# A change to a kernel

A Trainium2 kernel in Tile for eight cores. Each change is traced through the code before it is run; then its result is given, and at the end why.

## The inputs

From the reference program:

~~~python
D_MODEL = 1024
BATCH = 1
SEQ = 256
DEPTH = 1
RET_HEADS = 8
RET_DK = 64
RET_DV = 128
RET_CHUNK = 128
DIFF_HEADS = 8
DIFF_DK = 64
DIFF_DV = 2 * DIFF_DK
Q_BLOCK = 128
EPS = 1e-6
RET_QK = RET_HEADS * RET_DK
RET_V = RET_HEADS * RET_DV
DIFF_QK = DIFF_HEADS * 2 * DIFF_DK
DIFF_V = DIFF_HEADS * DIFF_DV
IN_SPLITS = (RET_QK, RET_QK, RET_V, RET_V, DIFF_QK, DIFF_QK, DIFF_V, DIFF_V, D_MODEL, D_MODEL)
N_IN = 2 * RET_QK + 2 * RET_V + 2 * DIFF_QK + 2 * DIFF_V + 2 * D_MODEL
DEPTH_2 = 2
N_A = DEPTH_2 // 2
N_B = DEPTH_2 - N_A
N_HEADS = 16
HEAD_DIM = D_MODEL // N_HEADS
D_FF = 2816
CONV_WIDTH = 31
RMS_EPS = 1e-6
LN_EPS = 1e-5
HALF_STEP = 0.5
_drawn_inputs = setup_float32
def setup_float32(seed=0):
    out = dict(first_inputs(seed))
    for name, value in second_inputs(seed + 1).items():
        if name != "x":
            out[name + "_2"] = value
    return out
def setup_float32(seed=0):
    import zlib
    import numpy as np
    out = dict(_drawn_inputs(seed))
    spreads = {}
    factors = {'ret_norm_g': 8.0,
     'diff_q_norm_g': 8.0,
     'diff_k_norm_g': 8.0,
     'diff_lq1': 200.0,
     'diff_lk1': 46.352,
     'diff_lq2': 8.0,
     'diff_lk2': 8.0,
     'diff_sub_norm_g': 8.0,
     'ffn1_norm_2': 5.305,
     'mix_norm_2': 4.666,
     'ffn2_norm_2': 6.256,
     'conv_b_pw1_2': 32.222,
     'conv_b_dw_2': 22.959,
     'conv_ln_g_2': 19.764,
     'conv_ln_b_2': 39.9,
     'conv_b_pw2_2': 28.198,
     'kv_norm_2': 18.5,
     'final_norm_2': 25.778}
    for name, (base, spread) in spreads.items():
        noise = np.random.default_rng([zlib.crc32(name.encode()), seed]).standard_normal(out[name].shape)
        drawn = base * np.exp(spread * noise) if base else spread * noise
        out[name] = __import__('jax').numpy.asarray(drawn.astype(out[name].dtype))
    for name, factor in factors.items():
        out[name] = (out[name] * factor).astype(out[name].dtype)
    return out
def setup_inputs():
    return {k: jnp.asarray(v).astype(jnp.bfloat16) for k, v in setup_float32(0).items()}
~~~

## The kernel

This version passes the check below. Parts that the changes do not touch are left out, as marked.

~~~python
import math
import ml_dtypes
import numpy as np
import concourse.bass as bass
from concourse import mybir
ALL = ("core_a", "core_b", "hbm")
BF = mybir.dt.bfloat16
F16 = mybir.dt.float16
F32 = mybir.dt.float32
OP = mybir.AluOpType
AF = mybir.ActivationFunctionType
AX = mybir.AxisListType
# ... lines 13 to 34 left out
def _tables():
# ... lines 36 to 41 left out
    rtab = np.zeros((8, 128, 256), np.float16)
    btab = np.zeros((8, 128, 256), ml_dtypes.bfloat16)
# ... lines 44 to 55 left out
R_DW, R_F1, R_MIX, R_F2, R_KV, R_FIN, R_BP2, R_BDW, R_LNG, R_LNB, R_BA, R_BG = (
    0, 31, 47, 63, 79, 87, 95, 103, 104, 105, 106, 107)
NV = 108
def kernel(tc, ins, outs):
    nc = tc.nc
    out = outs[0]
    V, S, T, G = nc.vector, nc.scalar, nc.tensor, nc.gpsimd
# ... lines 63 to 71 left out
    ):
        def W(shape, dt, name):
            return wp.tile(shape, dt, name=name)
        ov_next = [0, 0]
        def O(shape, dt, name, late=0):
            size = int(np.prod(shape[1:])) * mybir.dt.size(dt)
            off = ov_next[late]
            ov_next[late] = off + (size + 31) // 32 * 32
            return ov.tile(shape, dt, name=name, offset=off)
        def psA(shape, dt=F32):
            return pp.tile(shape, dt, name="psA", tag="A", bufs=3)
        def psB(shape, dt=F32):
            return pp.tile(shape, dt, name="psB", tag="B", bufs=3)
        def psC(shape, dt=F32):
            return pp.tile(shape, dt, name="psC", tag="C", bufs=2)
        pid = nc.sync.partition_id()
# ... lines 88 to 96 left out
        def vrow(tile_, r, n, src, eng=nc.gpsimd, cols=slice(0, 128)):
            eng.dma_start(out=tile_[r:r + n, cols], in_=src)
        for off in (0, 64):
# ... lines 100 to 115 left out
        vrow(vec, R_LNB, 1, ins["conv_ln_b_2"][:, :])
        w_in = ins["w_in"]
        def wcols(tile_ap, src, off, n, mul=128):
            nc.sync.dma_start(
                out=tile_ap,
                in_=src[:, bass.ds(pid * mul + off, n)].rearrange("(k p) c -> p k c", p=128),
            )
        w_qk_r = O([128, 8, 128], BF, "w_qk_r")
        w_qkd = O([128, 8, 256], BF, "w_qkd")
        w_v = O([128, 8, 256], BF, "w_v")
        w_gt = O([128, 8, 256], BF, "w_gt")
        w_mg = O([128, 8, 256], BF, "w_mg")
# ... lines 128 to 133 left out
        rtab = W([128, 256], F16, "rtab")
        btab = W([128, 256], BF, "btab")
        nc.sync.dma_start(out=btab[:], in_=d_btab[bass.ds(pid, 1), :, :].rearrange("a p c -> p (a c)"))
        nc.sync.dma_start(out=rtab[:], in_=d_rtab[bass.ds(pid, 1), :, :].rearrange("a p c -> p (a c)"))
        xo = W([32, 1024], BF, "xo")
        for t in range(2):
            nc.sync.dma_start(out=xo[16 * t:16 * t + 16, :], in_=ins["x"][0, bass.ds(pid * 16 + 128 * t, 16), :])
        wcols(w_gt[:, :, 0:128], w_in[0], 2048, 128)
        wcols(w_gt[:, :, 128:256], w_in[0], 6144, 128)
        wcols(w_mg[:, :, 0:128], w_in[0], 7168, 128)
        wcols(w_mg[:, :, 128:256], w_in[0], 8192, 128)
        w_ro = O([128, 8, 128], BF, "w_ro")
        w_do = O([128, 8, 128], BF, "w_do")
        nc.sync.dma_start(out=w_ro[:], in_=ins["ret_w_o"][0].rearrange("(k p) c -> p k c", p=128))
        nc.sync.dma_start(out=w_do[:], in_=ins["diff_w_o"][0].rearrange("(k p) c -> p k c", p=128))
        w_out = W([128, 1024], BF, "w_out")
        nc.sync.dma_start(out=w_out[:], in_=ins["w_out"][0])
        vrow(vec, R_BA, 1, ins["conv_b_pw1_2"][:, bass.ds(pid * 128, 128)], nc.sync)
        vrow(vec, R_BG, 1, ins["conv_b_pw1_2"][:, bass.ds(pid * 128 + 1024, 128)], nc.sync)
        pending = []
        def later(dst, src):
            pending.append((dst, src))
        def release(after=None):
            if pending:
                dst, src = pending.pop(0)
                ld = nc.sync.dma_start(out=dst, in_=src)
                if after is not None:
                    tc.add_manual_dep(
# ... lines 162 to 170 stand in the diff
            wd = mk([128, 3, 1024], BF, f"wd_{nm}{i}")
# ... lines 172 to 201 stand in the diff
        sel = cst[:, 384:400]
        nc.scalar.preload_act_table_set("natural_log_exp_and_others")
        ident16 = W([128, 128], F16, "ident16")
        rev16 = W([128, 128], F16, "rev16")
        ident32 = W([128, 128], F32, "ident32")
        V.tensor_copy(ident32[:], identb)
        V.tensor_copy(ident16[:], identb)
        V.tensor_copy(rev16[:], rev)
        ones32 = W([128, 128], F32, "ones32")
        onesb = W([128, 128], BF, "onesb")
        zeros = W([128, 256], F32, "zeros")
        V.memset(ones32[:], 1.0)
        V.memset(onesb[:], 1.0)
        V.memset(zeros[:], 0.0)
        gn = W([128, 8], F32, "gn")
        vc0 = W([128, NE], F32, "vc0")
        vc = W([128, NV], F32, "vc")
        def vcol(dst, src, n):
            vps = psC([128, 128], BF)
            T.transpose(vps[:, 0:n], src[0:n, :], identb[0:n, 0:n])
            V.tensor_copy(dst[:], vps[:, 0:n])
        vcol(gn, vecn, 8)
# ... lines 224 to 245 stand in the diff
        lo = O([128, 8, 256], F16, "lo")
        for c4 in range(2):
            xp = psA([128, 4, 256], BF)
            for c in range(4):
                for t in range(2):
                    T.transpose(xp[:, c, 128 * t:128 * t + 128], xt[:, t, 128 * (4 * c4 + c):128 * (4 * c4 + c) + 128], identb)
            for c in range(4):
                k = 4 * c4 + c
                S.activation(hi[:, k, :], xp[:, c, :], AF.Copy, scale=gn[:, k:k + 1])
                V.scalar_tensor_tensor(lo[:, k, :], xp[:, c, :], gn[:, k:k + 1], hi[:, k, :], op0=OP.mult, op1=OP.subtract)
        var1 = W([128, 2], F32, "var1")
        V.tensor_scalar(var1[:], ss[:], 1.0 / 1024, 1e-6, op0=OP.mult, op1=OP.add)
        rtok = W([128, 2], F32, "rtok")
        V.tensor_copy(rtok[:], var1[:])
        rsqrt_(rtok[:], [128, 2], "x")
        epsv = W([128, 2], F32, "epsv")
        V.tensor_scalar(epsv[:], var1[:], 64e-6, None, op0=OP.mult)
        dg = W([128, 2, 128], F32, "dg")
        for t in range(2):
            V.tensor_scalar(dg[:, t, :], identb, rtok[:, t:t + 1], None, op0=OP.mult)
        ssb = psC([128, 256])
        T.matmul(ssb[:], lhsT=ones32[:], rhs=dg[:].rearrange("p t c -> p (t c)"), start=True, stop=True)
        rstd1 = W([128, 256], F32, "rstd1")
        V.tensor_copy(rstd1[:], ssb[:])
        xres = [W([128, 8, 16], F32, f"xres{t}") for t in range(2)]
        xop = psC([128, 8, 32], BF)
        for c in range(8):
            T.transpose(xop[:, c, :], xo[:, 128 * c:128 * c + 128], identb[0:32, 0:32])
        for t in range(2):
            V.tensor_copy(xres[t][:], xop[:, :, 16 * t:16 * t + 16])
# ... lines 276 to 280 left out
        lps = psC([128, 2])
        T.matmul(lps[:], lhsT=ones32[:], rhs=lp[:, 0:2], start=True, stop=True)
        S.activation(lp[:, 2:4], lps[:], AF.Exp)
        lam = W([128, 1], F32, "lam")
        V.scalar_tensor_tensor(lam[:], lp[:, 2:3], 0.2, lp[:, 3:4], op0=OP.add, op1=OP.subtract)
        gcol = W([128, 8], F32, "gcol")
        V.tensor_scalar(gcol[:, 0:1], vc0[:, R_RET:R_RET + 1], math.sqrt(128.0), None, op0=OP.mult)
        V.tensor_scalar(gcol[:, 1:2], vc0[:, R_SUB:R_SUB + 1], 0.8 * math.sqrt(128.0), None, op0=OP.mult)
        V.tensor_scalar(gcol[:, 2:3], vc0[:, R_KG:R_KG + 1], 8.0, None, op0=OP.mult)
        def proj(ps, w, cols, rhs_list):
            n = len(rhs_list) * 8
            i = 0
            for rhs in rhs_list:
                for c in range(8):
                    T.matmul(ps, lhsT=w[:, c, cols], rhs=rhs[:, c, :], start=(i == 0), stop=(i == n - 1))
                    i += 1
        full = slice(0, 128)
        qkh = W([128, 2, 256], F16, "qkh")
        qkl = W([128, 2, 256], F16, "qkl")
        zqk, rq = [], []
        for t in range(2):
            pz = psA([128, 256])
            i = 0
            for src in (hi, lo):
                for c in range(8):
                    T.matmul(pz[:], lhsT=src[:, c, 128 * t:128 * t + 128], rhs=w_qkd[:, c, :], start=(i == 0), stop=(i == 15))
                    i += 1
            sq = sp.tile([128, 4, 64], F32, name="sq")
            S.activation(sq[:].rearrange("p a b -> p (a b)"), pz[:], AF.Square)
            rr = sp.tile([128, 4], F32, name="rr")
            V.tensor_reduce(rr[:], sq[:], axis=AX.X, op=OP.add)
            V.tensor_scalar(rr[:], rr[:], epsv[:, t:t + 1], None, op0=OP.add)
            rsqrt_(rr[:], [128, 4], "q")
            zn = sp.tile([128, 4, 64], F32, name="zn")
            V.tensor_tensor(zn[:], pz[:].rearrange("p (a b) -> p a b", b=64), rr[:].unsqueeze(2).to_broadcast([128, 4, 64]), op=OP.mult)
            pzt = psB([128, 2, 128])
            for j in range(2):
                T.transpose(pzt[:, j, :], zn[:, 2 * j:2 * j + 2, :].rearrange("p a b -> p (a b)"), ident32[:])
            cols = slice(128 * t, 128 * t + 128)
            for j, g_ in enumerate((vc0[:, R_QG:R_QG + 1], gcol[:, 2:3])):
                S.activation(qkh[:, j, cols], pzt[:, j, :], AF.Copy, scale=g_)
                V.scalar_tensor_tensor(qkl[:, j, cols], pzt[:, j, :], g_, qkh[:, j, cols], op0=OP.mult, op1=OP.subtract)
        pr = psA([128, 256])
        proj(pr[:], w_qk_r, full, [hi])
        qr = W([64, 256], F16, "qr")
        kr = W([64, 256], F16, "kr")
        V.tensor_tensor(qr[:], pr[0:64, :], rstd1[0:64, :], op=OP.mult)
        V.tensor_tensor(kr[:], pr[64:128, :], rstd1[64:128, :], op=OP.mult)
        vv = W([128, 2, 256], F16, "vv")
        for t in range(2):
            pv = psA([128, 256])
# ... lines 332 to 337 stand in the diff
            for j in range(2):
                pg = psA([128, 256])
                proj(pg[:], w_, slice(128 * j, 128 * j + 128), [hi])
                gg = sp.tile([128, 256], F32, name="gg")
                V.tensor_tensor(gg[:], pg[:], rstd1[:], op=OP.mult)
                tg = sp.tile([128, 256], F32, name="tg")
                V.tensor_scalar(tg[:], gg[:], -80.0, None, op0=OP.max)
                S.activation(tg[:], tg[:], AF.Exp, scale=-1.0)
                S.activation(tg[:], tg[:], AF.Ln, bias=1.0)
                if dst is sg:
                    S.activation(tg[:], tg[:], AF.Exp, scale=-1.0)
# ... lines 349 to 354 stand in the diff
        for j in range(31):
            G.tensor_scalar(diag[:, j, :], identb, vc[:, R_DW + j:R_DW + j + 1], 0.5, op0=OP.mult, op1=OP.mult)
        shared = []
        def X(shape, dt, name):
            t = W(shape, dt, name)
            shared.append(t)
            return t
        ago = [X([128, 8, 256], F16, f"ago{t}") for t in range(2)]
        NK = 7
        rsb2 = [[[X([128, 512], F16, f"rsb{i}_{t}_{h}") for h in range(2)] for t in range(2)] for i in range(2)]
        agb2 = [[X([128, 8, 128], F16, f"agb{i}_{t}") for t in range(2)] for i in range(2)]
        rst2 = [[X([128, 8, 16], F32, f"rst{i}_{t}") for t in range(2)] for i in range(2)]
        rsb = [rsb2[i % 2] for i in range(NK)]
        agb = [agb2[i % 2] for i in range(NK)]
        rst = [rst2[i % 2] for i in range(NK)]
        agk = [X([128, 8, 128], F16, f"agk{t}") for t in range(2)]
        lnb = [X([128, 8, 2], F32, f"lnb{t}") for t in range(2)]
# ... lines 372 to 398 stand in the diff
                def gained(j, hs):
# ... lines 400 to 497 stand in the diff
                    for c in range(8):
                        T.matmul(py[:, j, :], lhsT=w[:, c, :], rhs=ago[t][:, c, 128 * j:128 * j + 128], start=(c == 0), stop=(c == 7))
                mm = sp.tile([128, 2, 128], F32, name="mm")
# ... lines 501 to 576 stand in the diff
                    for c in range(8):
# ... lines 578 to 606 stand in the diff
                    for b in range(nb):
# ... lines 608 to 648 stand in the diff
                for c in range(8):
                    eng = nc.sync if c % 2 == 0 else nc.scalar
                    eng.dma_start(
# ... lines 652 to 654 stand in the diff
~~~

## The check

Each version is built for the chip and then run in the instruction-level simulator with its race detector on. The run must end, and the outputs must be finite and agree with the reference within bounds. A version can fail by a data race, a semaphore race, a deadlock, NaN or inf, wrong values, a read of memory that it has not written, or a refusal by the build. The simulator fills memory that was never written with NaN and refuses most reads of bytes that still belong to an earlier tile. Tile gives a tile its slot at its first write; tiles of one tag take their slots in the order in which the code first writes them, while other ready work may be reordered; a deadlock over slots is found when the kernel is built.

## Change 1, to the kernel above

~~~diff
--- before.py
+++ after.py
@@ -162,9 +162,9 @@
                         ld.ins,
                         after.ins.name,
                         mybir.DependencyInfo(mybir.DependencyClass.Sync, mybir.DependencyReason.DATA),
-                        reason="load behind an exchange",
+                        reason="load in a gap between exchanges",
                     )
-        def load_ffn(nm, i, n0=0):
+        def load_ffn(nm, i):
             mk = (lambda *a: O(*a, late=1)) if i else W
             wg = mk([128, 8, 352], BF, f"wg_{nm}{i}")
             wu = mk([128, 8, 352], BF, f"wu_{nm}{i}")
@@ -172,30 +172,30 @@
             for w_, src in ((wg, ins[f"{nm}_w_gate_2"]), (wu, ins[f"{nm}_w_up_2"])):
                 for k in range(2):
                     later(w_[:, 4 * k:4 * k + 4, :], src[i, 512 * k:512 * k + 512, :].rearrange("(k p) c -> p k c", p=128))
-            later(wd[:, 0:2, :], ins[f"{nm}_w_down_2"][i, 0:256, :].rearrange("(k p) c -> p k c", p=128))
+            for k in range(2):
+                later(wd[:, k, :], ins[f"{nm}_w_down_2"][i, 128 * k:128 * k + 128, :])
             later(wd[0:96, 2, :], ins[f"{nm}_w_down_2"][i, 256:352, :])
-            for _ in range(n0):
-                release()
             return wg, wu, wd
+        def latercols(dst, src, off, n):
+            for k in range(2):
+                rows = slice(512 * k, 512 * k + 512)
+                sl_ = src[rows, :] if off is None else src[rows, bass.ds(pid * n + off, n)]
+                later(dst[:, 4 * k:4 * k + 4, :], sl_.rearrange("(k p) c -> p k c", p=128))
         wf = {}
-        wf["ffn1", 0] = load_ffn("ffn1", 0, 4)
-        def latercols(dst, src, off, n):
-            later(dst, src[:, bass.ds(pid * n + off, n)].rearrange("(k p) c -> p k c", p=128))
+        wf["ffn1", 0] = load_ffn("ffn1", 0)
         w_pa = W([128, 8, 128], BF, "w_pa")
         w_pg = W([128, 8, 128], BF, "w_pg")
-        latercols(w_pa[:], ins["conv_w_pw1_2"][0], 0, 128)
-        latercols(w_pg[:], ins["conv_w_pw1_2"][0], 1024, 128)
+        latercols(w_pa, ins["conv_w_pw1_2"][0], 0, 128)
+        latercols(w_pg, ins["conv_w_pw1_2"][0], 1024, 128)
         w_p2 = W([128, 1024], BF, "w_p2")
         later(w_p2[:], ins["conv_w_pw2_2"][0])
+        while pending:
+            release()
         wf["ffn2", 0] = load_ffn("ffn2", 0)
         w_k = W([128, 8, 128], BF, "w_k")
         w_vv = W([128, 8, 128], BF, "w_vv")
-        latercols(w_k[:], ins["w_kv_2"], 0, 128)
-        latercols(w_vv[:], ins["w_kv_2"], 1024, 128)
         w_q = W([128, 8, 128], BF, "w_q")
-        later(w_q[:], ins["attn_w_q_2"][0].rearrange("(k p) c -> p k c", p=128))
         w_ao = W([128, 1024], BF, "w_ao")
-        later(w_ao[:], ins["attn_w_o_2"][0])
         identb = cst[:, 0:128]
         rev = cst[:, 128:256]
         maskr = cst[:, 256:384]
@@ -224,22 +224,30 @@
         def col(r, n=1):
             return vc[:, r:r + n]
         I32 = mybir.dt.int32
-        def rsqrt_(v, shape, tag):
+        def rsqrt_steps(v, shape, tag):
             y = sp.tile(shape, F32, name="rsy" + tag)
             h = sp.tile(shape, F32, name="rsh" + tag)
             a = sp.tile(shape, F32, name="rsa" + tag)
             V.tensor_scalar(a[:].bitcast(I32), v.bitcast(I32), 1, None, op0=OP.logical_shift_right)
+            V.tensor_scalar(h[:], v, -0.5, None, op0=OP.mult)
+            yield
             V.tensor_scalar(y[:].bitcast(I32), a[:].bitcast(I32), -1.0, float(0x5F3759DF), op0=OP.mult, op1=OP.add)
-            V.tensor_scalar(h[:], v, -0.5, None, op0=OP.mult)
+            yield
             for it in range(2):
                 if shape[1] == 1:
                     V.scalar_tensor_tensor(a[:], y[:], h[:], y[:], op0=OP.mult, op1=OP.mult)
                 else:
                     V.tensor_tensor(a[:], y[:], y[:], op=OP.mult)
+                    yield
                     V.tensor_tensor(a[:], a[:], h[:], op=OP.mult)
+                yield
                 V.scalar_tensor_tensor(y[:] if it == 0 else v, a[:], 1.5, y[:], op0=OP.add, op1=OP.mult)
+                yield
+        def rsqrt_(v, shape, tag):
+            for _ in rsqrt_steps(v, shape, tag):
+                pass
         ss = W([128, 2], F32, "ss")
-        junk = W([128, 1024], BF, "junk")
+        junk = O([128, 1024], BF, "junk")
         for t in range(2):
             V.scalar_tensor_tensor(junk[:], xt[:, t, :], 1.0, xt[:, t, :], op0=OP.mult, op1=OP.mult, accum_out=ss[:, t:t + 1])
         hi = O([128, 8, 256], F16, "hi")
@@ -332,6 +340,39 @@
             for c in range(8):
                 T.matmul(pv[:], lhsT=hi[:, c, 128 * t:128 * t + 128], rhs=w_v[:, c, :], start=(c == 0), stop=(c == 7))
             S.activation(vv[:, t, :], pv[:], AF.Copy, scale=rtok[:, t:t + 1])
+        def scores1(t):
+            kw = 128 * (t + 1)
+            q0 = 128 * t
+            pe = sp.tile([128, 2, 256], F16, name="pe")
+            sums = sp.tile([128, 2], F32, name="sums")
+            nm = sp.tile([128, 2], F32, name="nm")
+            for j in range(2):
+                rows = slice(64 * j, 64 * j + 64)
+                s_ = psB([128, 256])
+                T.matmul(s_[:, 0:kw], lhsT=identb, rhs=btab[:, 256 - kw:256], start=True, stop=False)
+                for n_, (a_, b_) in enumerate(((qkh, qkh), (qkl, qkh), (qkh, qkl))):
+                    T.matmul(s_[:, 0:kw], lhsT=a_[rows, 0, q0:q0 + 128], rhs=b_[rows, 1, 0:kw], start=False, stop=(n_ == 2))
+                V.tensor_reduce(nm[:, j:j + 1], s_[:, 0:kw], axis=AX.X, op=OP.max, negate=True)
+                S.activation(pe[:, j, 0:kw], s_[:, 0:kw], AF.Exp, bias=nm[:, j:j + 1], accum_out=sums[:, j:j + 1])
+            rc = sp.tile([128, 2], F32, name="rc")
+            V.reciprocal(rc[:], sums[:])
+            V.tensor_tensor(rc[:, 1:2], rc[:, 1:2], lam[:], op=OP.mult)
+            t2 = sp.tile([128, 256], F32, name="t2")
+            V.tensor_scalar(t2[:, 0:kw], pe[:, 1, 0:kw], rc[:, 1:2], None, op0=OP.mult)
+            aa = sp.tile([128, 256], F16, name="aa")
+            V.scalar_tensor_tensor(aa[:, 0:kw], pe[:, 0, 0:kw], rc[:, 0:1], t2[:, 0:kw], op0=OP.mult, op1=OP.subtract)
+            aT = sp.tile([128, 2, 128], F16, name="aT")
+            pt = psC([128, 2, 128], F16)
+            for b in range(t + 1):
+                T.transpose(pt[:, b, :], aa[:, 128 * b:128 * b + 128], ident16[:])
+            V.tensor_copy(aT[:, 0:t + 1, :], pt[:, 0:t + 1, :])
+            sc = sp.tile([128, 2, 128], F16, name="sc")
+            psc = psB([128, 2, 128])
+            for b in range(t + 1):
+                T.matmul(psc[:, b, :], lhsT=kr[:, 128 * b:128 * b + 128], rhs=qr[:, q0:q0 + 128], start=True, stop=True)
+            V.tensor_tensor(sc[:, 0:t + 1, :], psc[:, 0:t + 1, :], rtab[:, 256 - kw:256].rearrange("p (b n) -> p b n", n=128), op=OP.mult)
+            return aT, sc
+        sat = [scores1(t) for t in range(2)]
         sg = W([128, 2, 256], F32, "sg")
         mgs = W([128, 2, 256], F32, "mgs")
         for w_, dst in ((w_gt, sg), (w_mg, mgs)):
@@ -349,6 +390,28 @@
                     V.tensor_tensor(sg[:, j, :], tg[:], gg[:], op=OP.mult)
                 else:
                     S.activation(mgs[:, j, :], tg[:], AF.Exp, scale=-1.0)
+        last_exp = []
+        def values1(t, aT, sc):
+            q0 = 128 * t
+            po = psA([128, 2, 128])
+            for b in range(t + 1):
+                T.matmul(po[:, 0, :], lhsT=vv[:, b, 0:128], rhs=sc[:, b, :], start=(b == 0), stop=(b == t))
+            for b in range(t + 1):
+                T.matmul(po[:, 1, :], lhsT=vv[:, b, 128:256], rhs=aT[:, b, :], start=(b == 0), stop=(b == t))
+            o2 = sp.tile([128, 2, 128], BF, name="o2")
+            S.activation(o2[:], po[:], AF.Square)
+            pn = psC([128, 2, 128])
+            T.matmul(pn[:].rearrange("p a b -> p (a b)"), lhsT=onesb[:], rhs=o2[:].rearrange("p a b -> p (a b)"), start=True, stop=True)
+            rn = sp.tile([128, 2, 128], F32, name="rn")
+            V.tensor_scalar(rn[:], pn[:], 128e-6, None, op0=OP.add)
+            S.activation(rn[:], rn[:], AF.Ln)
+            last_exp.append(S.activation(rn[:], rn[:], AF.Exp, scale=-0.5))
+            V.tensor_tensor(rn[:], rn[:], sg[:, :, q0:q0 + 128], op=OP.mult)
+            o16 = sp.tile([128, 2, 128], F16, name="o16")
+            for j in range(2):
+                V.scalar_tensor_tensor(o16[:, j, :], po[:, j, :], gcol[:, j:j + 1], rn[:, j, :], op0=OP.mult, op1=OP.mult)
+            return o16
+        o16s = [values1(t, *sat[t]) for t in range(2)]
         vcol(vc, vec, NV)
         V.tensor_scalar(gcol[:, 3:4], col(R_BG), 0.5, None, op0=OP.mult)
         diag = W([128, 31, 128], BF, "diag")
@@ -372,27 +435,22 @@
         nsem = 2 + 4 * 2 * NK + 2 + 2
         with tc.collective(replica_groups=GROUPS, shared_outs=[s[:] for s in shared], sems=nsem) as cc:
             sem_i = [0]
-            def xchg(dst, src, loads=1, **pat):
+            def xchg(dst, src, **pat):
                 s = cc.sems[sem_i[0]]
                 sem_i[0] += 1
                 inc = cc.remote_dma_broadcast_einops(dst[:], src, remote_sem=s, **pat)
-                trig = cc.last_trigger
                 cc.wait_inc(s, inc, acquire=[dst[:]])
-                for _ in range(loads):
-                    release(trig)
-            def reduce_stage(i, t, lhs_list, scale, gains, bias=False):
-                n = len(lhs_list)
-                pds = [psB([128, 512]) for _ in range(2)]
-                for j, (lh, rw) in enumerate(lhs_list):
-                    for hh in range(2):
-                        T.matmul(pds[hh][:], lhsT=lh, rhs=rw[:, 512 * hh:512 * hh + 512], start=(j == 0), stop=(j == n - 1))
-                for hh in range(2):
-                    part = sp.tile([128, 512], F16, name=f"part{hh}")
-                    S.activation(part[:, 0:256], pds[hh][:, 0:256], AF.Copy)
-                    V.tensor_copy(part[:, 256:512], pds[hh][:, 256:512])
-                    xchg(rsb[i][t][hh], part[:], loads=hh, rearrange="R (S p) f -> S (R p) f")
-                if bias:
-                    V.tensor_tensor(xres[t][:], xres[t][:], col(R_BP2, 8).unsqueeze(2).to_broadcast([128, 8, 16]), op=OP.add)
+            for t in range(2):
+                xchg(ago[t], o16s[t][:].rearrange("p a b -> p (a b)"), repeat="R p f -> S p R f")
+            ld = nc.scalar.preload_act_table_set("silu_and_others")
+            for e_ in last_exp:
+                tc.add_manual_dep(
+                    ld.ins,
+                    e_.ins.name,
+                    mybir.DependencyInfo(mybir.DependencyClass.Sync, mybir.DependencyReason.DATA),
+                    reason="table set after the last exp",
+                )
+            def reduce_steps(i, t, scale, gains, bias=False):
                 sm = psC([128, 9, 16])
                 s2 = sp.tile([128, 8, 16], BF, name="s2")
                 xgs = [sp.tile([128, 8, 16], F16, name=f"xg{j}") for j in range(len(gains))]
@@ -400,98 +458,94 @@
                     gr = gains[j][0]
                     n_ = hs.stop - hs.start
                     V.tensor_tensor(xgs[j][:, hs, :], xres[t][:, hs, :], vc[:, gr + hs.start:gr + hs.stop].unsqueeze(2).to_broadcast([128, n_, 16]), op=OP.mult)
+                if bias:
+                    V.tensor_tensor(xres[t][:], xres[t][:], col(R_BP2, 8).unsqueeze(2).to_broadcast([128, 8, 16]), op=OP.add)
                 for hh in range(2):
                     hs = slice(4 * hh, 4 * hh + 4)
                     rb = rsb[i][t][hh]
                     for c in range(4):
                         T.matmul(sm[:, 4 * hh + c, :], lhsT=rb[:, 128 * c:128 * c + 128], rhs=sel, start=True, stop=True)
-                    V.scalar_tensor_tensor(xres[t][:, hs, :], sm[:, hs, :], scale, xres[t][:, hs, :], op0=OP.mult, op1=OP.add)
+                    r_ = V.scalar_tensor_tensor(xres[t][:, hs, :], sm[:, hs, :], scale, xres[t][:, hs, :], op0=OP.mult, op1=OP.add)
+                    if hh == 0:
+                        release(r_)
                     gained(0, hs)
                     S.activation(s2[:, hs, :], xres[t][:, hs, :], AF.Square)
+                    if hh == 0:
+                        yield
                 xchg(gains[0][1], xgs[0][:].rearrange("p a b -> p (a b)"), repeat="R p f -> S p R f")
+                yield
                 for c in range(8):
                     T.matmul(sm[:, 8, :], lhsT=onesb[:], rhs=s2[:, c, :], start=(c == 0), stop=(c == 7))
+                yield
                 rv = sp.tile([128, 16], F32, name="rv")
                 V.tensor_scalar(rv[:], sm[:, 8, :], 1.0 / 1024, 1e-6, op0=OP.mult, op1=OP.add)
-                rsqrt_(rv[:], [128, 16], "k")
+                yield
+                yield from rsqrt_steps(rv[:], [128, 16], "k")
                 xchg(rst[i][t], rv[:], repeat="R p f -> S p R f")
                 for j in range(1, len(gains)):
                     gained(j, slice(0, 8))
                     xchg(gains[j][1], xgs[j][:].rearrange("p a b -> p (a b)"), repeat="R p f -> S p R f")
+                yield
+            def down_steps(i, t, lhs_list):
+                n = len(lhs_list)
+                pds = [psB([128, 512]) for _ in range(2)]
+                for j, (lh, rw) in enumerate(lhs_list):
+                    for hh in range(2):
+                        mm_ = T.matmul(pds[hh][:], lhsT=lh, rhs=rw[:, 512 * hh:512 * hh + 512], start=(j == 0), stop=(j == n - 1))
+                yield
+                for hh in range(2):
+                    part = sp.tile([128, 512], F16, name=f"part{hh}")
+                    S.activation(part[:, 0:288], pds[hh][:, 0:288], AF.Copy)
+                    V.tensor_copy(part[:, 288:512], pds[hh][:, 288:512])
+                    xchg(rsb[i][t][hh], part[:], rearrange="R (S p) f -> S (R p) f")
+                    if hh == 0:
+                        release(mm_)
+                    yield
             def chunk(ag, c):
                 return ag[:, :, 16 * c:16 * c + 16]
             def rstd(i, t):
                 return rst[i][t][:].rearrange("p a b -> p (a b)")
             def rstd2(i, t, p=128):
                 return rst[i][t][0:p].rearrange("p a b -> p (a b)").unsqueeze(1).to_broadcast([p, 2, 128])
-            def ffn(nm, li, i, t, ag, gains):
+            def ffn_steps(nm, li, i, t, ag):
                 wg, wu, wd = wf[nm, li]
                 hid = sp.tile([128, 3, 128], F16, name="hid")
-                lhs = []
-                for m in range(3):
-                    mw = 128 if m < 2 else 96
-                    pg = psA([128, 2, 128])
+                pgs, gus = {}, {}
+                mws = (128, 128, 96)
+                def mm(m):
+                    mw = mws[m]
+                    pg = pgs[m] = psA([128, 2, 128])
                     for j, w in enumerate((wg, wu)):
                         for c in range(8):
                             T.matmul(pg[0:mw, j, :], lhsT=w[:, c, 128 * m:128 * m + mw], rhs=chunk(ag, c), start=(c == 0), stop=(c == 7))
-                    gu = sp.tile([128, 2, 128], F32, name="gu")
-                    V.tensor_tensor(gu[0:mw], pg[0:mw], rstd2(i - 1, t, mw), op=OP.mult)
-                    sl = sp.tile([128, 128], F32, name="sl")
+                def act(m):
+                    mw = mws[m]
+                    gu = gus[m] = sp.tile([128, 2, 128], F32, name="gu")
+                    V.tensor_tensor(gu[0:mw], pgs[m][0:mw], rstd2(i - 1, t, mw), op=OP.mult)
+                    sl = gus[m, "s"] = sp.tile([128, 128], F32, name="sl")
                     S.activation(sl[0:mw, :], gu[0:mw, 0, :], AF.Silu)
-                    V.tensor_tensor(hid[0:mw, m, :], sl[0:mw, :], gu[0:mw, 1, :], op=OP.mult)
-                    lhs.append((hid[0:mw, m, :], wd[0:mw, m, :]))
-                reduce_stage(i, t, lhs, 0.5, gains)
-            last_exp = []
-            def block1(t):
-                kw = 128 * (t + 1)
-                q0 = 128 * t
-                pe = sp.tile([128, 2, 256], F16, name="pe")
-                sums = sp.tile([128, 2], F32, name="sums")
-                nm = sp.tile([128, 2], F32, name="nm")
-                for j in range(2):
-                    rows = slice(64 * j, 64 * j + 64)
-                    s_ = psB([128, 256])
-                    T.matmul(s_[:, 0:kw], lhsT=identb, rhs=btab[:, 256 - kw:256], start=True, stop=False)
-                    for n_, (a_, b_) in enumerate(((qkh, qkh), (qkl, qkh), (qkh, qkl))):
-                        T.matmul(s_[:, 0:kw], lhsT=a_[rows, 0, q0:q0 + 128], rhs=b_[rows, 1, 0:kw], start=False, stop=(n_ == 2))
-                    V.tensor_reduce(nm[:, j:j + 1], s_[:, 0:kw], axis=AX.X, op=OP.max, negate=True)
-                    S.activation(pe[:, j, 0:kw], s_[:, 0:kw], AF.Exp, bias=nm[:, j:j + 1], accum_out=sums[:, j:j + 1])
-                rc = sp.tile([128, 2], F32, name="rc")
-                V.reciprocal(rc[:], sums[:])
-                V.tensor_tensor(rc[:, 1:2], rc[:, 1:2], lam[:], op=OP.mult)
-                t2 = sp.tile([128, 256], F32, name="t2")
-                V.tensor_scalar(t2[:, 0:kw], pe[:, 1, 0:kw], rc[:, 1:2], None, op0=OP.mult)
-                aa = sp.tile([128, 256], F16, name="aa")
-                V.scalar_tensor_tensor(aa[:, 0:kw], pe[:, 0, 0:kw], rc[:, 0:1], t2[:, 0:kw], op0=OP.mult, op1=OP.subtract)
-                aT = sp.tile([128, 2, 128], F16, name="aT")
-                pt = psC([128, 2, 128], F16)
-                for b in range(t + 1):
-                    T.transpose(pt[:, b, :], aa[:, 128 * b:128 * b + 128], ident16[:])
-                V.tensor_copy(aT[:, 0:t + 1, :], pt[:, 0:t + 1, :])
-                sc = sp.tile([128, 2, 128], F16, name="sc")
-                psc = psB([128, 2, 128])
-                for b in range(t + 1):
-                    T.matmul(psc[:, b, :], lhsT=kr[:, 128 * b:128 * b + 128], rhs=qr[:, q0:q0 + 128], start=True, stop=True)
-                V.tensor_tensor(sc[:, 0:t + 1, :], psc[:, 0:t + 1, :], rtab[:, 256 - kw:256].rearrange("p (b n) -> p b n", n=128), op=OP.mult)
-                po = psA([128, 2, 128])
-                for b in range(t + 1):
-                    T.matmul(po[:, 0, :], lhsT=vv[:, b, 0:128], rhs=sc[:, b, :], start=(b == 0), stop=(b == t))
-                for b in range(t + 1):
-                    T.matmul(po[:, 1, :], lhsT=vv[:, b, 128:256], rhs=aT[:, b, :], start=(b == 0), stop=(b == t))
-                o2 = sp.tile([128, 2, 128], BF, name="o2")
-                S.activation(o2[:], po[:], AF.Square)
-                pn = psC([128, 2, 128])
-                T.matmul(pn[:].rearrange("p a b -> p (a b)"), lhsT=onesb[:], rhs=o2[:].rearrange("p a b -> p (a b)"), start=True, stop=True)
-                rn = sp.tile([128, 2, 128], F32, name="rn")
-                V.tensor_scalar(rn[:], pn[:], 128e-6, None, op0=OP.add)
-                S.activation(rn[:], rn[:], AF.Ln)
-                last_exp.append(S.activation(rn[:], rn[:], AF.Exp, scale=-0.5))
-                V.tensor_tensor(rn[:], rn[:], sg[:, :, q0:q0 + 128], op=OP.mult)
-                o16 = sp.tile([128, 2, 128], F16, name="o16")
-                for j in range(2):
-                    V.scalar_tensor_tensor(o16[:, j, :], po[:, j, :], gcol[:, j:j + 1], rn[:, j, :], op0=OP.mult, op1=OP.mult)
-                xchg(ago[t], o16[:].rearrange("p a b -> p (a b)"), repeat="R p f -> S p R f")
-            def block1b(t):
+                def hidden(m):
+                    mw = mws[m]
+                    V.tensor_tensor(hid[0:mw, m, :], gus[m, "s"][0:mw, :], gus[m][0:mw, 1, :], op=OP.mult)
+                mm(0)
+                mm(1)
+                yield
+                act(0)
+                act(1)
+                yield
+                hidden(0)
+                yield
+                mm(2)
+                yield
+                hidden(1)
+                yield
+                act(2)
+                yield
+                hidden(2)
+                yield
+                yield from down_steps(i, t, [(hid[0:mws[m], m, :], wd[0:mws[m], m, :]) for m in range(3)])
+            FFN_MERGE = (0, 0, 2, 1, 1, 3, 1, 1, 1, 2)
+            def block1b_steps(t):
                 q0 = 128 * t
                 py = psA([128, 2, 128])
                 for j, w in enumerate((w_ro, w_do)):
@@ -501,76 +555,74 @@
                 V.tensor_tensor(mm[:], py[:], mgs[:, :, q0:q0 + 128], op=OP.mult)
                 m16 = sp.tile([128, 128], F16, name="m16")
                 V.tensor_tensor(m16[:], mm[:, 0, :], mm[:, 1, :], op=OP.add)
-                reduce_stage(0, t, [(m16[:], w_out)], 1.0, [(R_F1, agb[0][t])])
-            for t in range(2):
-                block1(t)
-            ld = nc.scalar.preload_act_table_set("silu_and_others")
-            for e_ in last_exp:
-                tc.add_manual_dep(
-                    ld.ins,
-                    e_.ins.name,
-                    mybir.DependencyInfo(mybir.DependencyClass.Sync, mybir.DependencyReason.DATA),
-                    reason="table set after the last exp",
-                )
-            for t in range(2):
-                block1b(t)
-            wf["ffn1", 1] = load_ffn("ffn1", 1)
-            wf["ffn2", 1] = load_ffn("ffn2", 1)
-            for t in range(2):
-                ffn("ffn1", 0, 1, t, agb[0][t], [(R_MIX, agb[1][t])])
+                yield
+                yield from down_steps(0, t, [(m16[:], w_out)])
             glu = W([128, 286], F16, "glu")
             V.memset(glu[:, 0:30], 0.0)
-            def conv(t):
+            cvs = {}
+            def conv1_steps(t):
                 ag = agb[1][t]
                 pg = psA([128, 2, 128])
-                for j, w in enumerate((w_pa, w_pg)):
+                for j, w in enumerate((w_pg, w_pa)):
                     for c in range(8):
                         T.matmul(pg[:, j, :], lhsT=w[:, c, :], rhs=chunk(ag, c), start=(c == 0), stop=(c == 7))
+                yield
                 gb = sp.tile([128, 2, 128], F32, name="gu")
                 V.tensor_tensor(gb[:], pg[:], rstd2(1, t), op=OP.mult)
                 th = sp.tile([128, 128], F32, name="th")
-                S.activation(th[:], gb[:, 1, :], AF.Tanh, bias=gcol[:, 3:4], scale=0.5)
+                S.activation(th[:], gb[:, 0, :], AF.Tanh, bias=gcol[:, 3:4], scale=0.5)
                 ab = sp.tile([128, 128], F32, name="ab")
-                V.tensor_scalar(ab[:], gb[:, 0, :], col(R_BA), None, op0=OP.add)
+                V.tensor_scalar(ab[:], gb[:, 1, :], col(R_BA), None, op0=OP.add)
                 V.scalar_tensor_tensor(glu[:, 30 + 128 * t:158 + 128 * t], th[:], 1.0, ab[:], op0=OP.add, op1=OP.mult)
+                yield
                 pc = psA([128, 128])
                 for j in range(31):
-                    T.matmul(pc[:], lhsT=diag[:, j, :], rhs=glu[:, 128 * t + j:128 * t + j + 128], start=(j == 0), stop=(j == 30))
-                cs = sp.tile([128, 2, 128], F32, name="cs")
+                    mm_ = T.matmul(pc[:], lhsT=diag[:, j, :], rhs=glu[:, 128 * t + j:128 * t + j + 128], start=(j == 0), stop=(j == 30))
+                    if j == 8:
+                        release(mm_)
+                        yield
+                release(mm_)
+                yield
+                cs = cvs[t] = sp.tile([128, 2, 128], F32, name="cs")
                 V.tensor_scalar(cs[:, 0, :], pc[:], col(R_BDW), None, op0=OP.add)
-                S.activation(cs[:, 1, :], cs[:, 0, :], AF.Square)
+                S.activation(cs[:, 1, :], pc[:], AF.Square, bias=col(R_BDW))
                 pst = psC([128, 2])
                 for j in range(2):
                     T.matmul(pst[:, j:j + 1], lhsT=cs[:, j, :], rhs=ones32[:, 0:1], start=True, stop=True)
                 row = sp.tile([128, 2], F32, name="row")
                 V.tensor_copy(row[:], pst[:])
                 xchg(lnb[t], row[:], repeat="R p f -> S p R f")
+                yield
+            CONV1_MERGE = (0, 2, 1, 4, 5)
+            def conv2_steps(t):
+                cs = cvs[t]
                 ms = sp.tile([128, 2], F32, name="ms")
                 V.tensor_reduce(ms[:], lnb[t][:].rearrange("p r j -> p j r"), axis=AX.X, op=OP.add)
                 V.tensor_scalar(ms[:], ms[:], 1.0 / 1024, None, op0=OP.mult)
                 ab2 = sp.tile([128, 2], F32, name="ab2")
                 V.tensor_tensor(ab2[:, 1:2], ms[:, 0:1], ms[:, 0:1], op=OP.mult)
                 V.scalar_tensor_tensor(ab2[:, 0:1], ms[:, 1:2], 1e-5, ab2[:, 1:2], op0=OP.add, op1=OP.subtract)
-                rsqrt_(ab2[:, 0:1], [128, 1], "l")
+                yield
+                for _ in rsqrt_steps(ab2[:, 0:1], [128, 1], "l"):
+                    pass
+                dl = sp.tile([128, 2, 128], F32, name="dl")
+                pb = psC([128, 2, 128])
                 V.scalar_tensor_tensor(ab2[:, 1:2], ms[:, 0:1], -1.0, ab2[:, 0:1], op0=OP.mult, op1=OP.mult)
-                dl = sp.tile([128, 2, 128], F32, name="dl")
                 for j in range(2):
-                    V.tensor_scalar(dl[:, j, :], identb, ab2[:, j:j + 1], None, op0=OP.mult)
-                pb = psC([128, 2, 128])
-                T.matmul(pb[:].rearrange("p a b -> p (a b)"), lhsT=ones32[:], rhs=dl[:].rearrange("p a b -> p (a b)"), start=True, stop=True)
+                    V.tensor_scalar(dl[:, j, :], ident32[:], ab2[:, j:j + 1], None, op0=OP.mult)
+                yield
+                for j in range(2):
+                    T.matmul(pb[:, j, :], lhsT=ones32[:], rhs=dl[:, j, :], start=True, stop=True)
                 dd = sp.tile([128, 128], F32, name="dd")
                 V.tensor_tensor(dd[:], pb[:, 0, :], cs[:, 0, :], op=OP.mult)
                 V.tensor_tensor(dd[:], pb[:, 1, :], dd[:], op=OP.add)
                 ac = sp.tile([128, 128], F16, name="ac")
                 S.activation(ac[:], dd[:], AF.Silu, bias=col(R_LNB), scale=col(R_LNG))
-                reduce_stage(2, t, [(ac[:], w_p2)], 1.0, [(R_F2, agb[2][t])], bias=True)
-            for t in range(2):
-                conv(t)
-            for t in range(2):
-                ffn("ffn2", 0, 3, t, agb[2][t], [(R_F1 + 8, agb[3][t]), (R_KV, agk[t])])
+                yield
+                yield from down_steps(2, t, [(ac[:], w_p2)])
             krev = W([128, 2, 128], F16, "krev")
             vrev = W([128, 2, 128], F16, "vrev")
-            def kvproj(t):
+            def kv_steps(t):
                 ag = agk[t]
                 pk = psA([128, 2, 128])
                 for j, w in enumerate((w_k, w_vv)):
@@ -578,29 +630,36 @@
                         T.matmul(pk[:, j, :], lhsT=w[:, c, :], rhs=chunk(ag, c), start=(c == 0), stop=(c == 7))
                 kv = sp.tile([128, 2, 128], F16, name="kv")
                 V.tensor_tensor(kv[:], pk[:], rstd2(3, t), op=OP.mult)
-                pt = psC([128, 2, 128], F16)
+                yield
+                pt = psA([128, 2, 128], F16)
                 for j in range(2):
                     T.transpose(pt[:, j, :], kv[:, j, :], ident16[:])
                 kvt = sp.tile([128, 2, 128], F16, name="kvt")
                 V.tensor_copy(kvt[:], pt[:])
-                pr = psC([128, 2, 128])
+                yield
+                pr = psA([128, 2, 128])
                 T.matmul(pr[:, 0, :], lhsT=kvt[:, 0, :], rhs=rev16[:], start=True, stop=True)
-                T.matmul(pr[:, 1, :], lhsT=rev16[:], rhs=kvt[:, 1, :], start=True, stop=True)
+                mm_ = T.matmul(pr[:, 1, :], lhsT=rev16[:], rhs=kvt[:, 1, :], start=True, stop=True)
+                release(mm_)
                 S.activation(krev[:, t, :], pr[:, 0, :], AF.Copy)
                 S.activation(vrev[:, t, :], pr[:, 1, :], AF.Copy)
-            for t in range(2):
-                ffn("ffn1", 1, 4, t, agb[3][t], [(R_MIX + 8, agb[4][t])])
-                kvproj(t)
-            def attn(t):
+                yield
+            def attn_steps(t):
                 nb = t + 1
+                nk = 128 * nb
                 ag = agb[4][t]
                 pq_ = psA([128, 128])
                 for c in range(8):
-                    T.matmul(pq_[:], lhsT=w_q[:, c, :], rhs=chunk(ag, c), start=(c == 0), stop=(c == 7))
+                    mm_ = T.matmul(pq_[:], lhsT=w_q[:, c, :], rhs=chunk(ag, c), start=(c == 0), stop=(c == 7))
+                release(mm_)
+                yield
                 q16 = sp.tile([128, 128], F16, name="q16")
                 V.scalar_tensor_tensor(q16[:], pq_[:], 0.125, rstd(4, t), op0=OP.mult, op1=OP.mult)
-                nk = 128 * nb
                 zs = [psB([128, nk]) for _ in range(2)]
+                th = sp.tile([128, 2, 256], F32, name="zth")
+                cp = sp.tile([128, 2, 257], F32, name="zcp")
+                wt = sp.tile([128, 2, 256], F16, name="zwt")
+                V.memset(cp[:, :, 0:1], 1.0)
                 for h in range(2):
                     rows = slice(64 * h, 64 * h + 64)
                     z = zs[h]
@@ -608,41 +667,37 @@
                         T.matmul(z[:, 128 * b:128 * b + 128], lhsT=q16[rows, :], rhs=krev[rows, t - b, :], start=True, stop=(b > 0))
                         if b == 0:
                             T.matmul(z[:, 0:128], lhsT=identb, rhs=maskr, start=False, stop=True)
-                th = sp.tile([128, 2, 256], F32, name="zth")
-                cp = sp.tile([128, 2, 257], F32, name="zcp")
-                wt = sp.tile([128, 2, 256], F16, name="zwt")
-                V.memset(cp[:, :, 0:1], 1.0)
+                    S.activation(th[:, h, 0:nk], z[:], AF.Tanh, scale=0.5)
+                yield
                 pw = psA([128, 2, 2, 128], F16)
                 wT = sp.tile([128, 2, 2, 128], F16, name="zwT")
                 for h in range(2):
-                    S.activation(th[:, h, 0:nk], zs[h][:], AF.Tanh, scale=0.5)
                     V.tensor_scalar(th[:, h, 0:nk], th[:, h, 0:nk], -0.5, 0.5, op0=OP.mult, op1=OP.add)
                     V.tensor_tensor_scan(cp[:, h, 1:nk + 1], th[:, h, 0:nk], zeros[:, 0:nk], 1.0, op0=OP.mult, op1=OP.add)
+                    yield
                     V.tensor_tensor(wt[:, h, 0:nk], cp[:, h, 0:nk], cp[:, h, 1:nk + 1], op=OP.subtract)
                     for b in range(nb):
                         T.transpose(pw[:, h, b, :], wt[:, h, 128 * b:128 * b + 128], ident16[:])
                     S.activation(wT[:, h, 0:nb, :], pw[:, h, 0:nb, :], AF.Copy)
-                po = psC([128, 128])
+                    yield
+                po = psB([128, 128])
                 for h in range(2):
                     rows = slice(64 * h, 64 * h + 64)
                     for b in range(nb):
                         T.matmul(po[rows, :], lhsT=vrev[:, t - b, rows], rhs=wT[:, h, b, :], start=(b == 0), stop=(b == t))
                 ao = sp.tile([128, 128], F16, name="ao")
                 V.tensor_copy(ao[:], po[:])
-                reduce_stage(5, t, [(ao[:], w_ao)], 1.0, [(R_F2 + 8, agb[5][t])])
-            for t in range(2):
-                attn(t)
-            for t in range(2):
-                ffn("ffn2", 1, 6, t, agb[5][t], [(R_FIN, agb[6][t])])
-            for t in range(2):
+                yield
+                yield from down_steps(5, t, [(ao[:], w_ao)])
+            def final(t):
+                ot = sp.tile([128, 8, 128], BF, name="ot")
+                pt = psA([128, 8, 128], F16)
+                for r in range(8):
+                    T.transpose(pt[:, r, :], agb[6][t][:, r, :], ident16[:])
                 rt = sp.tile([128, 8, 16], F32, name="rt")
                 V.tensor_tensor(rt[:], rst[6][t][:], sel.unsqueeze(1).to_broadcast([128, 8, 16]), op=OP.mult)
                 rf = sp.tile([128, 8], F32, name="rf")
                 V.tensor_reduce(rf[:], rt[:], axis=AX.X, op=OP.add)
-                ot = sp.tile([128, 8, 128], BF, name="ot")
-                pt = psA([128, 8, 128], F16)
-                for r in range(8):
-                    T.transpose(pt[:, r, :], agb[6][t][:, r, :], ident16[:])
                 for r in range(3):
                     S.activation(ot[:, r, :], pt[:, r, :], AF.Copy, scale=rf[:, r:r + 1])
                 V.tensor_tensor(ot[:, 3:8, :], pt[:, 3:8, :], rf[:, 3:8].unsqueeze(2).to_broadcast([128, 5, 128]), op=OP.mult)
@@ -652,3 +707,57 @@
                         out=out[0, 128 * t:128 * t + 128, 128 * c:128 * c + 128].rearrange("(r s) p -> s r p", s=16),
                         in_=ot[16 * c:16 * c + 16, :, :],
                     )
+            def steps(g, n=1000):
+                for _ in range(n):
+                    if g is None or next(g, "end") == "end":
+                        return
+            def merge(f, r, pattern):
+                for n_ in pattern:
+                    steps(f, 1)
+                    steps(r, n_)
+                steps(f)
+                steps(r)
+            def chain(*gs):
+                for g in gs:
+                    yield from g
+            stage = {
+                0: (1.0, lambda t: [(R_F1, agb[0][t])]),
+                1: (0.5, lambda t: [(R_MIX, agb[1][t])]),
+                2: (1.0, lambda t: [(R_F2, agb[2][t])]),
+                3: (0.5, lambda t: [(R_F1 + 8, agb[3][t]), (R_KV, agk[t])]),
+                4: (0.5, lambda t: [(R_MIX + 8, agb[4][t])]),
+                5: (1.0, lambda t: [(R_F2 + 8, agb[5][t])]),
+                6: (0.5, lambda t: [(R_FIN, agb[6][t])]),
+            }
+            def red(i, t):
+                sc_, g_ = stage[i]
+                return reduce_steps(i, t, sc_, g_(t), bias=(i == 2))
+            ENG = {mybir.EngineType.PE, mybir.EngineType.DVE, mybir.EngineType.Activation, mybir.EngineType.Pool, mybir.EngineType.SP}
+            with tc.manual_schedule(engines=ENG):
+                steps(block1b_steps(0))
+                wf["ffn1", 1] = load_ffn("ffn1", 1)
+                merge(block1b_steps(1), red(0, 0), (0, 0, 2, 3))
+                latercols(w_k, ins["w_kv_2"], 0, 128)
+                latercols(w_vv, ins["w_kv_2"], 1024, 128)
+                latercols(w_q, ins["attn_w_q_2"][0], None, 128)
+                later(w_ao[:], ins["attn_w_o_2"][0])
+                wf["ffn2", 1] = load_ffn("ffn2", 1)
+                merge(ffn_steps("ffn1", 0, 1, 0, agb[0][0]), red(0, 1), FFN_MERGE)
+                merge(ffn_steps("ffn1", 0, 1, 1, agb[0][1]), red(1, 0), FFN_MERGE)
+                merge(conv1_steps(0), red(1, 1), CONV1_MERGE)
+                merge(conv1_steps(1), conv2_steps(0), (0, 0, 0, 3, 3))
+                merge(conv2_steps(1), red(2, 0), (2, 3, 4, 1, 1, 1))
+                merge(ffn_steps("ffn2", 0, 3, 0, agb[2][0]), red(2, 1), FFN_MERGE)
+                merge(ffn_steps("ffn2", 0, 3, 1, agb[2][1]), red(3, 0), FFN_MERGE)
+                merge(ffn_steps("ffn1", 1, 4, 0, agb[3][0]), red(3, 1), FFN_MERGE)
+                merge(ffn_steps("ffn1", 1, 4, 1, agb[3][1]), red(4, 0), FFN_MERGE)
+                steps(kv_steps(0))
+                merge(attn_steps(0), chain(kv_steps(1), red(4, 1)), (1, 2, 3, 3, 2, 2, 1, 1, 1))
+                merge(attn_steps(1), red(5, 0), (0, 2, 2, 3, 2, 2, 1))
+                merge(ffn_steps("ffn2", 1, 6, 0, agb[5][0]), red(5, 1), FFN_MERGE)
+                merge(ffn_steps("ffn2", 1, 6, 1, agb[5][1]), red(6, 0), FFN_MERGE)
+                final(0)
+                steps(red(6, 1))
+                final(1)
+                while pending:
+                    release()
~~~

### Trace

1. Hunks in order.
   - `load_ffn` loses `n0`; the `wd` load splits into two; `latercols` becomes two half loads.
   - `while pending: release()` drains the first loads; the `w_k`, `w_vv`, `w_q` and `w_ao` loads move later.
   - `rsqrt_` becomes a generator; `junk` moves from `W` to `O`.
   - Block 1 splits into `scores1` and `values1`, before the collective. `xchg` no longer releases loads.
   - `reduce_stage` splits into `down_steps` (psB, `rsb`) and `reduce_steps` (psC, `agb`, `rst`).
   - FFN, conv, kv and attention become generators. Conv swaps its two columns. Kv moves from psC to psA, and attention's `po` from psC to psB.
   - A driver merges all of them inside `tc.manual_schedule(engines=ENG)`.

2. Is every late weight loaded before its first read? Initially 7 items are pending for ffn2,0 (wg 2, wu 2, wd 3). After `block1b_steps(0)`, ffn1,1 adds items 8–14. After the next merge, `w_k` is 15–16, `w_vv` 17–18, `w_q` 19–20, `w_ao` 21, and ffn2,1 is 22–28.
   Each `down_steps` and each `red` releases one, `conv1_steps` two, `kv_steps` one and `attn_steps` one of its own.
   Running totals: block1b(0) 1; block1b(1)+red(0,0) 3; two ffn1 merges 5, 7; conv1(0)+red(1,1) 10; conv1(1)+conv2(0) 13; conv2(1)+red(2,0) 15; two ffn2 merges 17, 19; ffn1,1 21, 23; kv(0) 24; attn(0)+kv(1)+red(4,1) 28.

3. Needs against totals. ffn2,0 needs 7 and finds 15. ffn1,1 needs 14 and finds 19. kv(0) needs 18 and finds 23. attn(0) needs 20 for `w_q` and finds 24, and its down step needs 21. ffn2,1 needs 28 and finds exactly 28 released before `ffn_steps("ffn2", 1, 6, 0, ...)`. The stage 1 and 2 weights ffn1,0, `w_pa`, `w_pg` and `w_p2` leave in the drain loop. No read runs ahead of its load.

4. Do the late overlay tiles overwrite `w_ro` or `w_do` too soon? They come from `O(..., late=1)` and share offsets with early tiles. Their first load is item 8, released in conv1(0), and block1b(1), the last printed reader of `w_ro` and `w_do`, is written well before that. `hi`, `lo` and `junk` are read only before the collective. The overlay's size is left out, so `junk`'s extra 2048 bytes cannot be totalled; `W` shrinks by the same amount.

5. Do the semaphores suffice? `nsem = 2 + 4 * 2 * NK + 2 + 2` gives 62. Use is ago 2, seven stages times two halves times (2 rsb + 1 agb + 1 rst) = 56, agk 2, lnb 2: 62. Each exchange takes its own `cc.sems[sem_i[0]]`, so no two share one.

6. Can a remote write land on a buffer still being read? `rsb`, `agb` and `rst` alternate by `i % 2`.
   - `agb[i+2][t]` is sent only after all cores' `rsb[i+2][t]` arrive. Each of those follows that core's stage i+1 reading of `agb[i][t]`.
   - `rsb[i+2][t]` follows agb[i+1] from every core, whose `xres` operand depends on both halves of stage i.
   - The unusual case is kv, which reads `rst[3][t]` outside the stage chain. `rst[5][1]` goes out only after every core's stage 5 part for t=1, which consumes `krev` and `vrev` of kv(1). kv(0) likewise feeds attn(0).
   - `rst[1]` read by conv1 feeds `glu`, `cs` and the stage 2 part. These chains hold.

7. Does any merged consumer precede its producer in the fixed order? ffn stage 1 t=0 needs red(0,0), finished in the previous merge because `merge` ends with `steps(f)` and `steps(r)`. Conv1(1) needs red(1,1), finished beside conv1(0). conv2(1) follows conv1(1), which sends `lnb[1]`. red(2,0) follows conv2(0)'s parts.
   In attention, the first two pattern entries 1 and 2 run all three kv(1) steps; attn(0) reads only index 0. attn(1) finds `krev[:, 1, :]` and red(4,1) done. final(0) follows red(6,0), final(1) follows red(6,1).

8. Can PSUM slots lock an in-order engine? A tile is dangerous if a later tile of its tag is written, with no other slot of the tag free, while its own last reader is still to come.
   - psC, 2 slots: `sm` lives across a red. Beside it come only `pst` (conv1) or `pb` (conv2). Conv1(1) beside conv2(0) has `pst` and `pb`.
   - psA, 3 slots: ffn has m=0, 1 and later 2; `act(0)` and `act(1)` already read the first two before `mm(2)`. attn(0) writes `pq_`, kv(1) `pk`; `q16` reads `pq_` before `pt` and `pr` need room, and `pw` comes afterwards.
   - psB, 3 slots: `z` pairs are read in the step that writes them; `po` is copied before `pds`. No merge runs two down steps.
   None locks.

9. Can SBUF slots lock it? In ffn, `act(0)` and `act(1)` come before `hidden(0)`, so `gu` needs two slots. The pool's `bufs` is in left-out lines, so this cannot be settled. `cs` needs less than it seems: with pattern (0, 0, 0, 3, 3), conv2(0)'s third step reads `cvs[0]` before conv1(1)'s fifth step writes `cvs[1]`. `o16`, `aT` and `sc` also have two alive, but before manual scheduling.

10. Can a load's wait close a cycle? `release(r_)` and `release(mm_)` make SP wait on DVE or PE instructions written earlier. The remote waits are symmetrical: every core sends `rsb` before the red that awaits it. All edges point back in the written order.

11. Values. In conv the gate is now `w_pg` in column 0, with Tanh on `gb[:, 0, :]` and `gcol[:, 3:4]`; `col(R_BA)` is added to column 1. That is consistent. `S.activation(cs[:, 1, :], pc[:], AF.Square, bias=col(R_BDW))` computes (pc+b)², as before, since ACTIVATE applies bias before the function.
    `dl` from `ident32` is the same identity. In `rsqrt_steps`, only `h` and `y` swap, and they are independent. The bias add in red(2,t) still precedes the `xres` sum.

12. PSUM rules. `pb` is written by two start=True matmuls in one bank. The Trainium skill's PSUM page says `first_mm` clears bits and not data, and nothing accumulates afterwards, so column 0 survives. `sm[:, 8, :]` accumulates alone, with the other groups finished. The 288/224 split of `pds` has ScalarE and VectorE on one bank; Tile orders same-bank pairs. kv's F16 transposes write even, contiguous runs. GpSimd gains no PSUM operand.

13. Shapes. `wd[:, k, :]` is [128, 1024] against rows 128k to 128k+128. Half loads are [128, 4, 128]; `w_q` with `off=None` takes all its columns, as before. FFN's m=2 reads only rows 0:96 of `wd`, which are written.

14. Weighing. No printed line gives a failure. The riskiest new access is stage 6's read of ffn2,1, whose 28th load is released in attn(0)'s down step, closed by `release(mm_)` there and the count in steps 2–3. What remains is unseen: the `bufs` of `sp` for `gu`, where one slot would deadlock, and the overlay's size. The forecast is a pass.

Verdict before the run: it passes the check (chance of passing: 77 in 100).

### Result

The version passed the check.

## Why change 1 passed

A near version read memory that it had not written, or went out of bounds:

~~~text
concourse.bass_interp.WorkerFailure: Worker process crashed during simulation: 1 (exit code 1), 2 (exit code 1), 3 (exit code 1), 4 (exit code 1), 5 (exit code 1), 6 (exit code 1), 7 (exit code 1), 8 (exit code 1)
Worker 1 raised RuntimeError: Attempt to read data for sbuf tensor wd_ffn21_786 (id: 155) accessed memory that's potentially conflicting with
- hi_215 (line 80, id: 46)
(The other workers' errors are in this exception's `raised`, and on stderr.)
~~~

From that version to this one:

~~~diff
--- before.py
+++ after.py
@@ -580,4 +580,5 @@
                     mm_ = T.matmul(pc[:], lhsT=diag[:, j, :], rhs=glu[:, 128 * t + j:128 * t + j + 128], start=(j == 0), stop=(j == 30))
                     if j == 8:
+                        release(mm_)
                         yield
                 release(mm_)
@@ -639,5 +640,6 @@
                 pr = psA([128, 2, 128])
                 T.matmul(pr[:, 0, :], lhsT=kvt[:, 0, :], rhs=rev16[:], start=True, stop=True)
-                T.matmul(pr[:, 1, :], lhsT=rev16[:], rhs=kvt[:, 1, :], start=True, stop=True)
+                mm_ = T.matmul(pr[:, 1, :], lhsT=rev16[:], rhs=kvt[:, 1, :], start=True, stop=True)
+                release(mm_)
                 S.activation(krev[:, t, :], pr[:, 0, :], AF.Copy)
                 S.activation(vrev[:, t, :], pr[:, 1, :], AF.Copy)
@@ -649,5 +651,6 @@
                 pq_ = psA([128, 128])
                 for c in range(8):
-                    T.matmul(pq_[:], lhsT=w_q[:, c, :], rhs=chunk(ag, c), start=(c == 0), stop=(c == 7))
+                    mm_ = T.matmul(pq_[:], lhsT=w_q[:, c, :], rhs=chunk(ag, c), start=(c == 0), stop=(c == 7))
+                release(mm_)
                 yield
                 q16 = sp.tile([128, 128], F16, name="q16")
~~~

The decisive rule comes from the code: a weight queued with `later` is loaded only when `release` pops it, in queue order, and a read can depend only on loads written before it. So the pops before a read must reach that weight's place in `pending`.

After the drain loop 28 loads are queued. `wg`, `wu` and `wd` of ffn2,1 are 22–23, 24–25 and 26–28. Up to stage 6, conv1 in this version calls `release` 4 times, kv 2, attn's query projection 2, and the down and reduce steps 23. The 28th load leaves in attn(0)'s `down_steps`, and three further calls, in the attn(1)/red(5,0) merge, find the queue empty. So `wd[0:mws[m], m, :]` is read after all its loads.

The near version lacks one `release(mm_)` in each of conv1, kv and attn, each run twice: six calls. Of 31 calls before `ffn_steps("ffn2", 1, 6, 0, ...)`, 25 remain, enough for `wg` and `wu` only. red(5,1) then pops 26 within that merge, before the down matmuls, leaving 27 and 28 queued. The message names `wd_ffn21_786` against `hi_215`: an overlay tile read while its bytes were still `hi`'s. The first offending read is likely `wd[:, 1, :]`, since the message names no slice. With fewer of the three lines missing: not run.

On a chip. No chip run of this version is shown, and a pass in the simulator leaves that open.

The trace in hindsight. The forecast was right. Steps 2 and 3 decided it: queue positions and pops were counted to 28, and step 14 named ffn2,1, the weights whose last loads came too late in the near version.

Step 4 is false where it says item 8 is "released in conv1(0)". Seven pops precede that merge, and `CONV1_MERGE` runs red(1,1)'s first step before conv1's third, so `release(r_)` in red(1,1) pops item 8. It still follows block1b(1), so the conclusion stands.

Step 2's totals stop at attn(0); the attn(1)/red(5,0) merge adds three calls. Steps 4 and 9 left the overlay's size and `sp`'s `bufs` open, since those lines are left out; the pass settles that this build has room and no slot cycle.

To carry over. When weight loads are queued and popped one at a time from compute steps, count the pops that run before each first read, in merge order, against that weight's position in the queue.
